# A change to a kernel

A Trainium2 kernel in Tile. Each change is traced through the code before it is run; then its result is given, and at the end why.

## The inputs

From the reference program:

~~~python
D_MODEL = 1024
BATCH = 1
SEQ = 512
DEPTH = 2
GRID_W = 64
PLE_DIM = 256
N_EVEN = (DEPTH + 1) // 2
N_ODD = DEPTH // 2
EPS = 1e-6
RWKV_HEADS = 8
RWKV_HEAD_DIM = 64
RWKV_WIDTH = RWKV_HEADS * RWKV_HEAD_DIM
DECAY_RANK = 64
ICLR_RANK = 64
GATE_RANK = 128
RWKV_SHIFT_COLS = 3 * RWKV_WIDTH + DECAY_RANK + ICLR_RANK
RWKV_COLS = RWKV_SHIFT_COLS + GATE_RANK
RWKV_GN_EPS = 64e-5
HYENA_WIDTH = D_MODEL - RWKV_WIDTH
HYENA_COLS = 3 * HYENA_WIDTH
SHORT_CONV = 3
FILTER_EMB = 17
FILTER_HIDDEN = 64
DECAY_MIN = math.log(1e-2) / 1.5
DECAY_MAX = math.log(1e-2) / 0.3
IN_COLS = RWKV_COLS + HYENA_COLS
NA_HEADS = 16
NA_HEAD_DIM = D_MODEL // NA_HEADS
NA_WIN_ROWS_MAX = 8
NA_WIN_COLS = 16
D_FF = 2816
FFN_CONV = 3
HEAD_DIM = 64
MIX_WIDTH = D_MODEL
N_HEADS_DIL = (MIX_WIDTH // 2) // HEAD_DIM
DIL_CONFIGS = ((128, 1), (512, 4), (2048, 16))
N_HEADS_MLA = (MIX_WIDTH // 2) // HEAD_DIM
MLA_NOPE = HEAD_DIM
MLA_ROPE = HEAD_DIM // 2
MLA_V = HEAD_DIM
Q_LORA = D_MODEL // 4
def setup_inputs(seed=0):
    out = dict(first_inputs(seed))
    for name, value in second_inputs(seed + 1).items():
        if name != "x":
            out[name + "_2"] = value
    return out
def setup_inputs(seed=0):
    import zlib
    import numpy as np
    out = dict(_drawn_inputs(seed))
    spreads = {}
    factors = {'rwkv_w_up': 4.985,
     'rwkv_a0': 4.795,
     'rwkv_k_k': 8.0,
     'rwkv_k_a': 8.0,
     'rwkv_ln_w': 8.0,
     'rwkv_ln_b': 8.0,
     'hy_f_freq': 3.183,
     'na_norm': 8.0,
     'na_q_g': 8.0,
     'na_k_g': 8.0,
     'na_rpb': 6.662,
     'ffn_norm': 3.646,
     'ffn_conv_b': 3.58,
     'ple_norm': 8.0,
     'b_mod_2': 4.707,
     'g_norm_mix_2': 8.0,
     'g_q_dil_2': 8.0,
     'g_k_dil_2': 8.0,
     'g_cq_2': 8.0,
     'w_q_up_2': 3.897,
     'g_ckv_2': 8.0,
     'g_q_nope_2': 23.927,
     'g_q_rope_2': 28.118,
     'g_k_nope_2': 28.326,
     'g_k_rope_2': 26.398,
     'g_norm_mlp_2': 7.566}
    for name, (base, spread) in spreads.items():
        noise = np.random.default_rng([zlib.crc32(name.encode()), seed]).standard_normal(out[name].shape)
        drawn = base * np.exp(spread * noise) if base else spread * noise
        out[name] = jnp.asarray(drawn.astype(out[name].dtype))
    for name, factor in factors.items():
        out[name] = (out[name] * factor).astype(out[name].dtype)
    return out
~~~

## The kernel

This version passes the check below. Parts that the changes do not touch are left out, as marked.

~~~python
import math
from contextlib import ExitStack, contextmanager
import numpy as np
import concourse.bass as bass
import concourse.tile as tile
from concourse import mybir
F32 = mybir.dt.float32
F32R = mybir.dt.float32r
I32 = mybir.dt.int32
AF = mybir.ActivationFunctionType
ALU = mybir.AluOpType
AX = mybir.AxisListType
PSUM = bass.MemoryType.PSUM
P = 128
D = 1024
S = 512
NKD = D // P
DFF = 2816
EPS = 1e-6
# ... lines 20 to 24 left out
        self.cols, self.at = [], {}
# ... lines 26 to 28 left out
        self.at[name] = len(self.cols)
# ... lines 30 to 32 left out
def layout(inp):
# ... lines 34 to 49 left out
    out["na_qk"] = tiles_of(w[:, : 2 * D])
    out["na_v"] = np.ascontiguousarray(
        w[:, 2 * D :].reshape(NKD, P, 2, 512).transpose(2, 0, 1, 3).reshape(16, P, 1, 512)
# ... lines 53 to 55 left out
    vec.add("na_qg", np.tile(a["na_q_g"][0], 2))
    vec.add("na_kg", np.tile(a["na_k_g"][0], 2))
    out["rpb"] = np.ascontiguousarray(np.pad(a["na_rpb"][0].transpose(0, 2, 1), ((0, 0), (8, 8), (0, 0))))
    mask = []
    for c0, k0, n in ((0, 0, 24), (16, 8, 32), (48, 40, 24)):
# ... lines 61 to 63 left out
        mask.append(np.repeat(np.repeat(np.where(ok, 0, -1e30), 8, 0), 8, 1))
# ... lines 65 to 67 left out
    for i in range(2):
# ... lines 69 to 77 left out
        out[f"in_r{i}"] = np.ascontiguousarray(
            np.concatenate([rope, rope[:, sw]], axis=1).reshape(NKD, P, 64).transpose(1, 0, 2)[None]
        )
        out[f"in_v{i}"] = np.ascontiguousarray(w[:, 1024:1536].reshape(NKD, P, 1, 512))
        u = a["w_q_up_2"][i].reshape(256, 8, 96)
        out[f"q_up{i}"] = tiles_of(
# ... lines 84 to 86 left out
        out[f"kn_up{i}"] = tiles_of(np.ascontiguousarray(u[..., :64].reshape(P, 512)))
# ... lines 88 to 96 left out
        vec.add(f"gqr{i}", np.tile(g, 4))
        vec.add(f"gqs{i}", np.tile(g[sw], 4))
# ... lines 99 to 108 left out
    rows = [([2 * j + (p >= 64) for p in range(P)], 64) for j in range(8)]
    rows += [([16] * P, 256), ([17] * P, 128), ([18 if p < 64 else -1 for p in range(P)], 32)]
    rows += [([16 + 4 * j + p // 32 for p in range(P)], 32) for j in range(2)]
    sel = np.zeros((P, len(rows), 32), np.float32)
    cast = np.zeros((64, len(rows), P), np.float32)
    for j, (r, cnt) in enumerate(rows):
# ... lines 115 to 122 left out
    return out, vec.at
def mix_layout(a, out, vec):
# ... lines 125 to 148 left out
    for d, (inc, exc, mid) in enumerate(((i <= j, i < j, i < 32), (i >= j, i > j, i >= 32))):
        for c in (slice(0, 64), slice(64, P)):
# ... lines 151 to 158 left out
    lev.append([m.T for m in lev[0]])
# ... lines 160 to 168 left out
    out["hy_feats"] = np.ascontiguousarray(np.concatenate([t, np.cos(ang64), -np.sin(ang64)], 1).T.astype(f32))
    lo, hi = math.log(1e-2) / 1.5, math.log(1e-2) / 0.3
    deltas = np.abs(np.linspace(lo, hi, 512, dtype=f32))
    decay = np.exp((-t * deltas).astype(np.float64)).astype(f32)
    out["hy_decay"] = np.ascontiguousarray(decay.reshape(4, P, 512).transpose(1, 0, 2))
    n, f = np.arange(S)[:, None], np.arange(S)[None, :]
    th = 2 * math.pi * ((n * f) % (2 * S)) / (2 * S)
    fc, fs = np.cos(th), -np.sin(th)
    fs[:, 0] = (-1.0) ** np.arange(S)
    out["dft_c"], out["dft_s"] = tiles_of(fc.astype(f32)), tiles_of(fs.astype(f32))
# ... lines 179 to 184 stand in the diff
        self.bg = []
        pool = lambda name, **k: ctx.enter_context(tc.tile_pool(name=name, bufs=1, **k))
        self.const = pool("const")
        self.wp = pool("wp")
        self.xp = pool("xp")
        self.dram = pool("dram", space=bass.MemoryType.DRAM)
        nc = self.nc
        self.vecs = self.const.tile([P, ins["vecs"].shape[1]], F32, name="vecs")
# ... lines 193 to 197 left out
        self.weng = nc.gpsimd
# ... lines 199 to 201 left out
    def make_x(self):
        pool = self.ctx.enter_context(self.tc.tile_pool(name="x", bufs=1, side="right"))
        self.x = [pool.tile([P, S], F32, name=f"xr{k}") for k in range(NKD)]
    def load(self):
        self.make_x()
        for k in range(NKD):
            self.nc.scalar.dma_start(self.x[k], self.ins["xT"][:, k])
    def v(self, name, i=0):
        c = self.at[name] + i
        return self.vecs[:, c : c + 1]
# ... lines 212 to 214 left out
    def tmp(self):
        return self.xp.tile([P, S], F32, name="tmp", bufs=3)
    @contextmanager
    def banks(self, **n):
        with self.tc.tile_pool(name="ps", bufs=1, space=PSUM) as self.ps:
            self.nb = n
            yield
    def psum(self, kind="g"):
        return self.ps.tile([P, S], F32, name=f"ps_{kind}", tag=f"ps_{kind}", bufs=self.nb[kind])
    def tick(self, n=1):
        for _ in range(n):
            for g in list(self.bg):
                if next(g, self) is self:
                    self.bg.remove(g)
    def split_weights(self, wd, m, k0, k1):
        nc = self.nc
        n = k1 - k0
        shape = [P, n, wd.shape[3]]
        raw = self.wp.tile(shape, F32, name="raw", tag="raw", bufs=3)
        nc.sync.dma_start(raw, wd[m, :, k0:k1])
        h = self.wp.tile(shape, F32R, name="wh", tag="wh", bufs=self.nw)
        l = self.wp.tile(shape, F32R, name="wl", tag="wl", bufs=self.nw)
        nc.scalar.activation(h, raw, AF.Copy)
        self.weng.tensor_sub(l, raw, h.bitcast(F32))
        return h, l
    def split(self, h, l, src, eng=None):
        nc = self.nc
        nc.scalar.activation(h, src, AF.Copy)
        (eng or nc.vector).tensor_sub(l, src, h.bitcast(F32))
    def mm3(self, out, wh, wl, xh, xl, first, last):
        nc = self.nc
        nc.tensor.matmul(out, wh, xh, start=first, stop=False)
        nc.tensor.matmul(out, wh, xl, start=False, stop=False)
        nc.tensor.matmul(out, wl, xh, start=False, stop=last)
    def gemm(self, wd, ms, xs, evac, k0=0, k1=None, lead=0, tick=1):
        k1 = wd.shape[2] if k1 is None else k1
        ms = list(ms)
        groups = ([ms[:lead]] if lead else []) + [[m] for m in ms[lead:]]
        for g in groups:
            pss = [self.psum() for m in g]
            for c in range(k0, k1, 4):
                n = min(4, k1 - c)
                ws = [self.split_weights(wd, m, c, c + n) for m in g]
                for i in range(n):
                    k = c - k0 + i
                    xh, xl = xs[k]
                    for (h, l), o in zip(ws, pss):
                        self.mm3(o[: wd.shape[3]], h[:, i], l[:, i], xh, xl, k == 0, k == k1 - k0 - 1)
            for m, o in zip(g, pss):
                evac(m, o)
                self.tick(tick)
    def rsqrt(self, out, v, scale, eps, pool, tag, ty=None, op=ALU.add):
        nc = self.nc
        t, y = ty or [pool.tile(list(out.shape), F32, name=f"rs_{c}{tag}", bufs=2) for c in "ty"]
        nc.vector.tensor_scalar(t, v, scale, eps, ALU.mult, op)
        nc.scalar.activation(y, t, AF.Abs_reciprocal_sqrt)
        nc.vector.scalar_tensor_tensor(t, t, -0.5, y, ALU.mult, ALU.mult)
        nc.vector.tensor_mul(t, t, y)
        nc.vector.scalar_tensor_tensor(out, t, 1.5, y, ALU.add, ALU.mult)
# ... lines 274 to 277 left out
    def rms(self, perm=False):
        nc = self.nc
        acc = None
        for k in range(NKD):
            acc = self.add_square(acc, self.xv(k, perm), perm)
        return self.rms_of(acc)
    def add_square(self, acc, x, perm=False):
        nc = self.nc
        sq = self.tmp()
        nc.scalar.activation(self.tv(sq, perm), x, AF.Square)
        if acc is not None:
            nc.gpsimd.tensor_add(sq, sq, acc)
        return sq
    def rms_of(self, acc):
        nc = self.nc
        o = self.psum("a")
# ... lines 294 to 296 left out
        self.rsqrt(rc, o[:, : S // P], 1.0 / D, EPS, self.xp, "n")
        o = self.psum("a")
        for j in range(S // P):
            nc.tensor.matmul(o[:, j * P : (j + 1) * P], rc[:, j : j + 1].to_broadcast([P, P]), self.ident, start=True, stop=True)
        r = self.xp.tile([P, S], F32, name="R", tag="R", bufs=1)
        nc.scalar.activation(r, o, AF.Copy)
        return r, rc
    def scaled_parts(self, g, perm=False):
        nc = self.nc
        return [self.scaled_part(g, k, self.xv(k, perm), perm) for k in range(NKD)]
    def scaled_part(self, g, k, x, perm=False):
# ... lines 308 to 310 left out
        nc.scalar.activation(hv, x, AF.Copy, scale=self.v(g, k))
        nc.vector.scalar_tensor_tensor(lv, x, self.v(g, k), hv.bitcast(F32), ALU.mult, ALU.subtract)
        return h, l
    def ffn(self, i):
# ... lines 315 to 317 left out
        xs = self.scaled_parts(f"ffn_norm{i}")
        R, _ = self.rms()
        with tc.tile_pool(name=f"ffn{i}", bufs=1) as pool:
            def conv(o, m):
                u = pool.tile([P, S], F32, name="u", bufs=3)
                nc.vector.tensor_mul(u, o, R)
# ... lines 324 to 345 left out
    def ple(self, i):
        nc, tc = self.nc, self.tc
        with tc.tile_pool(name=f"ple{i}", bufs=1) as pool:
# ... lines 349 to 353 left out
            xs = self.scaled_parts(f"ple_norm{i}")
            R, _ = self.rms()
# ... lines 356 to 368 left out
    def mod(self):
# ... lines 370 to 376 left out
        self.mpool = self.bgctx.enter_context(self.tc.tile_pool(name="mod", bufs=1))
        self.bg.append(self.mod_steps(act))
        self.edges()
    def mod_steps(self, act):
# ... lines 381 to 383 left out
        def load(n):
            if n < len(steps):
                i, c, k = steps[n]
                ws.append(self.mpool.tile([P, D], F32, name="wmod", tag="wmod", bufs=3))
# ... lines 388 to 415 left out
    def modulated_parts(self, i, c):
        nc = self.nc
        R, _ = self.rms()
        xs = []
# ... lines 420 to 429 left out
    def mlp(self, i):
        nc, tc = self.nc, self.tc
        xs = self.modulated_parts(i, 1)
# ... lines 433 to 449 left out
    def mix(self):
        nc, tc = self.nc, self.tc
        with ExitStack() as ctx:
# ... lines 453 to 460 left out
            xs, acc = [], None
# ... lines 462 to 468 left out
            R, _ = self.rms_of(acc)
            z = {}
            def take(m, o):
                t = zp.tile([P, S + 2], F32, name="z", tag="z", bufs=6)
                nc.gpsimd.memset(t[:, :1], 0.0)
                nc.gpsimd.memset(t[:, S + 1 :], 0.0)
                nc.vector.tensor_mul(t[:, 1 : S + 1], o, R)
                z[m] = t
# ... lines 477 to 490 left out
            rp = ctx.enter_context(tc.tile_pool(name="rwkv", bufs=1, side="right"))
            self.rw_states(rp, c)
            pp = ctx.enter_context(tc.tile_pool(name="rwprep", bufs=1, side="right"))
# ... lines 494 to 505 left out
            fill, prev = filler(), None
            for g in range(8):
# ... lines 508 to 519 left out
                if g == 7:
# ... lines 521 to 523 left out
                    fill = filler2()
# ... lines 525 to 549 left out
    def rw_setup(self, mp):
        nc, ins = self.nc, self.ins
# ... lines 552 to 571 left out
        raw = self.tmp().rearrange("p (a b c) -> p a b c", a=2, b=2)
# ... lines 573 to 606 left out
        gate = [self.xp.tile([P, S], F32R, name="tmp", bufs=3) for i in range(2)]
# ... lines 608 to 613 left out
    def rw_norms(self, mp, c, z):
        nc = self.nc
        ss = self.psum("a")
# ... lines 617 to 621 left out
        c.rs = self.small_rsqrt(ss, mp, "kk", 64.0, 1e-24, ALU.max)
# ... lines 623 to 626 left out
    def rw_prep(self, rp, pp, c, z, p, d):
        nc, ins = self.nc, self.ins
        LOGW = -math.exp(-0.5)
        new = lambda dt=F32: pp.tile([P, S], dt, name="pt", tag="pt", bufs=7)
        raw = pp.tile([P, 2, P], F32, name="upraw", bufs=1)
# ... lines 632 to 643 left out
        sg = new()
        v4 = lambda t: t.rearrange("p (a b) -> p a b", a=4)
        nc.vector.tensor_add(v4(sg), v4(o), w0[:, None, :].to_broadcast([P, 4, P]))
        nc.scalar.activation(sg, sg, AF.Tanh, scale=0.5)
# ... lines 648 to 660 left out
        last, first = (63, 0) if d == 0 else (0, 63)
# ... lines 662 to 665 left out
        nxt, cur = (slice(1, 8), slice(0, 7)) if d == 0 else (slice(0, 7), slice(1, 8))
# ... lines 667 to 677 left out
        nc.scalar.activation(k, a, AF.Identity, scale=c.ka[:, 1, p : p + 1], bias=c.ka[:, 0, p : p + 1])
# ... lines 679 to 710 left out
    def rw_invert(self, rp, c, d, g):
        nc = self.nc
        KR, BK, v = g["KR"], g["BK"], g["v"]
        new = lambda n, b: rp.tile([P, 4, 2, 64], F32, name=n, bufs=b)
# ... lines 715 to 809 left out
    def rw_chain(self, rp, c, g):
# ... lines 811 to 815 left out
        order = range(8) if d == 0 else range(7, -1, -1)
# ... lines 817 to 857 left out
    def rw_out(self, c, p, g, out=None):
# ... lines 859 to 863 left out
        sq, t, gate = self.tmp(), self.tmp(), self.tmp()
# ... lines 865 to 867 left out
        nc.tensor.matmul(o, c.blocks, sq, start=True, stop=True)
# ... lines 869 to 879 left out
    def hy_filter(self, pool):
        nc, ins = self.nc, self.ins
# ... lines 882 to 901 left out
        raw = pool.tile([P, 2], F32, name="altraw")
# ... lines 903 to 905 left out
        for j in range(4):
# ... lines 907 to 909 left out
            for d in range(2):
# ... lines 911 to 914 left out
                sq = pool.tile([P, S], F32, name="sq", bufs=4)
# ... lines 916 to 933 left out
        self.rsqrt(self.hy_n, o[:, :4], 1.0, EPS, pool, "h")
        self.spec = self.dram.tile([2, 4, P, S], F32, name="spec")
        ny = self.psum("c")
# ... lines 937 to 939 left out
        yield
        def store(part, m, o):
            t = pool.tile([P, S], F32, name="pm", bufs=3)
            nc.scalar.activation(t, o, AF.Copy)
            if part == 1 and m == 0:
                nc.scalar.activation(t[:1], ny[:1], AF.Copy)
            nc.gpsimd.dma_start(self.spec[part, m], t)
        for part, wd, parts in ((0, ins["dft_c"], plus), (1, ins["dft_s"], minus)):
            for m in range(4):
                self.gemm(wd, [m], parts, lambda m, o: store(part, m, o), tick=0)
                yield
    def hy_conv(self, pool, xs, R):
        nc = self.nc
        c = {}
        def evac(m, o):
            u = self.tmp()
            nc.vector.tensor_mul(u, o, R)
            part, i = divmod(m, 4)
# ... lines 958 to 964 left out
        for m in range(4):
            for p in (1, 2, 0):
                self.gemm(self.ins["hy_in"], [m + 4 * p], xs, evac)
                yield
    def conv3(self, c, u, w, b, m):
        nc = self.nc
        nc.scalar.activation(c, u, AF.Identity, scale=self.v(f"{w}w1", m), bias=self.v(b, m))
        nc.vector.scalar_tensor_tensor(c[:, 1:], u[:, : S - 1], self.v(f"{w}w0", m), c[:, 1:], ALU.mult, ALU.add)
        nc.vector.scalar_tensor_tensor(c[:, : S - 1], u[:, 1:], self.v(f"{w}w2", m), c[:, : S - 1], ALU.mult, ALU.add)
    def hy_long(self, pool, pp):
# ... lines 975 to 978 left out
        for c in range(4):
            s = t2()
            nc.gpsimd.dma_start(s, self.spill[c])
            o = self.psum()
            for j in range(4):
                nc.tensor.transpose(o[:, j * P : (j + 1) * P], s[:, j * P : (j + 1) * P], self.ident)
            for j in range(4):
                t = slice(c * P, (c + 1) * P)
                self.split(st[j][0][:, t], st[j][1][:, t], o[:, j * P : (j + 1) * P])
        yield
        spec = [self.pair(k) for k in range(NKD)]
        held = {}
        def product(m, i, o):
            t = t2()
            nc.scalar.activation(t, o, AF.Copy)
# ... lines 994 to 997 left out
            kr, ki = self.tmp(), self.tmp()
# ... lines 999 to 1011 left out
            for k, t in ((m, re), (4 + m, a)):
                self.split(*spec[k], t)
        for m in range(4):
            self.gemm(self.ins["dft_c"], [m], st, lambda _, o: product(m, 0, o))
            self.gemm(self.ins["dft_s"], [m], st, lambda _, o: product(m, 1, o))
            yield
        yt = [pt().bitcast(F32) for j in range(4)]
        for m in range(4):
            self.gemm(self.ins["idft"], [m], spec, lambda m, o: nc.scalar.activation(yt[m], o, AF.Copy))
            yield
        outs = []
        for c in range(4):
# ... lines 1024 to 1026 left out
            o = self.psum()
# ... lines 1028 to 1033 left out
            self.split(h, l, s)
            outs.append((h, l))
            if "yb" in self.dbg:
                nc.sync.dma_start(self.dbg["yb"][:, c], s)
        yield outs
    def edges(self):
# ... lines 1040 to 1043 left out
        self.bg.append(self.edge_steps(self.mpool))
    def edge_steps(self, pool):
# ... lines 1046 to 1048 left out
        yield
        for h0 in range(0, 16, 4):
            mst = pool.tile([P, 4, 256], F32, name="mst")
            for i in range(16):
# ... lines 1053 to 1056 left out
                if i % 4 == 3:
                    yield
            nc.scalar.activation(mst, mst, AF.Copy, scale=8.0)
            for h in range(4):
                b = pool.tile([P, 640], F32, name="nb", tag="nb", bufs=2)
# ... lines 1062 to 1064 left out
                yield
    def na(self):
        nc, tc = self.nc, self.tc
        with ExitStack() as ctx:
            pool = ctx.enter_context(tc.tile_pool(name="na", bufs=1))
            raw, rs, sums = {}, {}, {}
            new = lambda: pool.tile([P, S], F32, name="raw", tag="raw", bufs=18)
            vh = [pool.tile([P, D], F32R, name=f"vh{j}") for j in range(4)]
            vl = [pool.tile([P, D], F32R, name=f"vl{j}") for j in range(4)]
            def value(j, o, c):
# ... lines 1075 to 1115 stand in the diff
                nc.vector.tensor_add(x, x, self.tv(o, True))
            es = [[pool.tile([P, P * len(t[4])], F32, name=f"e{b}{j}") for j, t in enumerate(self.TQ)] for b in range(2)]
# ... lines 1118 to 1143 stand in the diff
        nc = self.nc
        bias = pool.tile([P, 640], F32, name="bias", bufs=2)
        nc.sync.dma_start(bias, self.nbias[h])
        qs, kh, kl = self.stacked(q, k, h, pool)
        pth = pool.tile([P, 10, P], F32R, name="pth", bufs=2)
        ptl = pool.tile([P, 10, P], F32R, name="ptl", bufs=2)
        for j, (k0, n, o0, b0, kts) in enumerate(self.TQ):
            o = self.psum("s")
            q = qs[:, j * P : (j + 1) * P]
            nc.tensor.matmul(o[:, :n], q, kh[:, k0 : k0 + n], start=True, stop=False)
# ... lines 1154 to 1160 stand in the diff
            nk = len(kts)
            for t in range(nk):
                nc.tensor.transpose(o[:, t * P : (t + 1) * P], e[:, t * P : (t + 1) * P], self.ident)
            o = o[:, : nk * P].rearrange("p (t c) -> p t c", c=P)
            b = (0, 1, 4, 7)[j]
            b = slice(b, b + 2 * nk - 1, 2)
            nc.scalar.activation(pth[:, b], o, AF.Copy)
            nc.vector.tensor_sub(ptl[:, b], o, pth[:, b].bitcast(F32))
        o = self.psum("o")[:64]
        c = slice(64 * h, 64 * h + 64)
        parts = ((1, 0, 3, 2), (2, 3, 4, 7), (2, 1, 3, 5), (0, 0, 2, 0), (3, 2, 4, 8))
        for i, (k, j0, j1, b) in enumerate(parts):
# ... lines 1173 to 1184 stand in the diff
        nc.sync.dma_start(kh[r2].bitcast(F32), kh[r].bitcast(F32))
        nc.gpsimd.tensor_sub(kl[r], k, kh[r].bitcast(F32))
        nc.sync.dma_start(kl[r2].bitcast(F32), kl[r].bitcast(F32))
# ... lines 1188 to 1200 stand in the diff
        nc = self.nc
        c = self.const
        self.sel = c.tile(list(self.ins["sel"].shape), F32, name="sel")
        nc.sync.dma_start(self.sel, self.ins["sel"])
        self.cast = c.tile(list(self.ins["cast"].shape), F32R, name="cast")
        n = self.cast.shape[1]
        with self.tc.tile_pool(name="setup1", bufs=1) as pool:
            raw = pool.tile([64, n, P], F32, name="castraw")
            nc.sync.dma_start(raw, self.ins["cast"])
            nc.scalar.activation(self.cast, raw, AF.Copy)
    def setup2(self):
        nc = self.nc
        c = self.const2 = self.ctx.enter_context(self.tc.tile_pool(name="const2", bufs=1))
        self.cos = c.tile([P, S], F32, name="cos")
        self.sin = c.tile([P, S], F32, name="sin")
# ... lines 1216 to 1221 left out
        self.bg.append(self.bias_steps(bp, dist, ln))
    def bias_steps(self, pool, dist, ln):
        nc = self.nc
        pi = pool.tile([P, S], I32, name="pi")
        nc.sync.dma_start(pi, self.ins["pos"].to_broadcast([P, S]))
# ... lines 1227 to 1229 left out
        for n, src in (("k", pi), ("q", qi)):
            hi, lo = [pool.tile(list(src.shape), F32, name=f"{n}{i}") for i in range(2)]
            t = pool.tile(list(src.shape), I32, name="ti", bufs=2)
            nc.vector.tensor_scalar(t, src, 12, None, ALU.arith_shift_right)
            nc.vector.tensor_copy(hi, t)
            nc.vector.tensor_scalar(hi, hi, 4096.0, None, ALU.mult)
            t = pool.tile(list(src.shape), I32, name="ti", bufs=2)
            nc.vector.tensor_scalar(t, src, 4095, None, ALU.bitwise_and)
            nc.vector.tensor_copy(lo, t)
            parts += [hi, lo]
            yield
        khi, klo, qhi, qlo = parts
        for j in range(4):
            t = self.tmp()
# ... lines 1244 to 1246 left out
            yield
# ... lines 1248 to 1251 left out
        yield
        nc.scalar.activation(self.sin, ang, AF.Sin, scale=self.v("rope_sign"))
# ... lines 1254 to 1257 left out
        nc.scalar.activation(self.cos, ang, AF.Sin)
        yield
        for h in range(8):
            for j in range(4):
                b = pool.tile([P, S], F32, name="b", tag="b", bufs=2)
                nc.scalar.activation(b, dist[:, j], AF.Copy, scale=-8.0 * 2.0 ** -(h + 1))
                nc.gpsimd.tensor_add(b, b, ln[:, 384 - P * j :][:, :S])
                nc.sync.dma_start(self.dbias[h, j], b)
                yield
    def reduce_turns(self, ang, pool, shape):
        nc = self.nc
        n = pool.tile(shape, F32, name="turns", bufs=2)
        big = 12582912.0
        nc.vector.tensor_scalar(n, ang, 1 / (2 * math.pi), big, ALU.mult, ALU.add)
        nc.vector.tensor_scalar(n, n, -big, None, ALU.add)
        rest = 2 * math.pi
        for bits in (5, 13, 21, None):
            part = rest if bits is None else math.floor(rest * 2.0**bits) / 2.0**bits
            rest -= part
            nc.vector.scalar_tensor_tensor(ang, n, -part, ang, ALU.mult, ALU.add)
        nc.vector.tensor_scalar(ang, ang, 3.1415925, -3.1415925, ALU.min, ALU.max)
# ... lines 1279 to 1288 stand in the diff
        return rs
    def cast_rows(self, rs, j, kind="a"):
        o = self.psum(kind)
        self.nc.tensor.matmul(o, self.cast[:, j], rs, start=True, stop=True)
        return o
    def by_token(self, wd, xs, put):
        nk = len(xs)
        for js in ([[j] for j in range(4)] if nk == 1 else [range(4)]):
            pss = [self.psum() for _ in js]
            for k in range(nk):
                if k or not js[0]:
                    wh, wl = self.split_weights(wd, k, 0, 1)
                xh, xl = xs[k]
                for j, o in zip(js, pss):
                    t = slice(j * P, (j + 1) * P)
                    self.mm3(o, xh[:, t], xl[:, t], wh[:, 0], wl[:, 0], k == 0, k == nk - 1)
            for j, o in zip(js, pss):
                put(j, o)
                self.tick()
    def values(self, wd, xs, pool):
        vs = []
        def put(j, o):
            h = pool.tile([P, S], F32R, name="vh", tag="vh", bufs=8)
            l = pool.tile([P, S], F32R, name="vl", tag="vl", bufs=8)
            self.split(h, l, o)
            vs.append((h, l))
        self.by_token(wd, xs, put)
        return vs
    def head(self, scores, scale, vs, col, pool, put):
        nc = self.nc
        out = self.psum("o")[:64]
        for half in range(2):
            pth = pool.tile([P, 2, 4, P], F32R, name="pth", bufs=2)
            ptl = pool.tile([P, 2, 4, P], F32R, name="ptl", bufs=2)
            for jj in range(2):
                s, mx = scores(2 * half + jj)
                e = pool.tile([P, S], F32, name="e", bufs=3)
                self.probabilities(e, s, mx, scale, pool, nc.scalar if jj else nc.vector)
                o = self.psum("t")
                for k in range(4):
                    nc.tensor.transpose(o[:, k * P : (k + 1) * P], e[:, k * P : (k + 1) * P], self.ident)
                nc.scalar.activation(pth[:, jj], o, AF.Copy)
                nc.vector.tensor_sub(ptl[:, jj], o, pth[:, jj].bitcast(F32))
            w = slice(half * 256, half * 256 + 256)
            for k, (vh, vl) in enumerate(vs):
                v = slice(col, col + 64)
                self.mm3(out[:, w], vh[:, v], vl[:, v], pth[:, :, k], ptl[:, :, k], k == 0, k == 3)
        put(out)
    def attn(self, i):
        nc, tc = self.nc, self.tc
        with ExitStack() as ctx:
            pool = ctx.enter_context(tc.tile_pool(name=f"attn{i}", bufs=1))
# ... lines 1341 to 1353 stand in the diff
                ss = self.psum("a")
                self.gemm(self.ins[f"in_f{i}"], range(3), xs, lambda m, o: take(m, o, pat[m], ss, m == 0), lead=3)
                self.gemm(self.ins[f"in_r{i}"], [0], xs, lambda m, o: take("r", o, 10, ss, rows=64))
                self.gemm(self.ins[f"in_f{i}"], range(3, 11), xs, lambda m, o: take(m, o, pat[m], ss, False, m == 10))
                rs = self.small_rsqrt(ss, pool, "A")
                vs = self.values(self.ins[f"in_v{i}"], xs, pool)
                def normed(name, j, g, k):
                    h, l = self.pair(k)
                    o = self.cast_rows(rs, j)
                    t = raw.pop(name)
                    nc.vector.scalar_tensor_tensor(t, t, g, o, ALU.mult, ALU.mult)
                    self.split(h, l, t, nc.gpsimd)
                    return h, l
                cq = [normed(m, 8, self.v(f"gcq{i}", m), 5 + m) for m in range(2)]
                ckv = [normed(2, 9, self.v(f"gckv{i}"), 7)]
            ctx.enter_context(self.banks(g=2, a=1, s=2, t=2, o=1))
            outs = {k: self.pair(k) for k in range(4)}
            def put(h, o):
                oh, ol = outs[h // 2]
                r = slice(64 * (h % 2), 64 * (h % 2) + 64)
                nc.scalar.activation(oh[r], o, AF.Copy)
                nc.vector.tensor_sub(ol[r], o, oh[r].bitcast(F32))
            mla = {}
            def prepare():
                ss = self.psum("a")
# ... lines 1379 to 1409 stand in the diff
                for _ in range(2):
                    next(fill, None)
            for _ in fill:
                pass
# ... lines 1414 to 1431 stand in the diff
            g = self.v(f"gkr{i}")
            nc.vector.scalar_tensor_tensor(t[:32], kr[:32], g[:32], self.cos[:32], ALU.mult, ALU.mult)
            nc.vector.scalar_tensor_tensor(t[32:64], kr[32:64], g[32:64], self.sin[32:64], ALU.mult, ALU.mult)
            krot = self.tmp()[:32]
            nc.vector.tensor_add(krot, t[:32], t[32:64])
# ... lines 1437 to 1476 stand in the diff
                self.gemm(self.ins[f"out2{i}"], [h], first, add, 0, 4)
            self.gemm(self.ins[f"out2{i}"], range(NKD), [outs[k] for k in range(4, NKD)], add, 4, NKD)
    def store(self):
        for k in range(NKD):
            self.nc.sync.dma_start(self.out[:, k], self.x[k])
STAGES = "mix mod ffn.0 ple.0 drain na setup2 ffn.1 drain ple.1 attn.0 mlp.0 attn.1 mlp.1".split()
def body(ctx, tc, ins, at, out, stages=None, dbg=None):
    net = Net(ctx, tc, ins, at, out)
    net.dbg = dbg or {}
    for s in stages or STAGES:
        name, *args = s.split(".")
# ... lines 1488 to 1490 left out
def kernel(**inputs):
    import concourse.bacc as bacc
    from concourse.bass_utils import run_bass_kernel_spmd
    arrays, at = layout(inputs)
    nc = bacc.Bacc("TRN2", target_bir_lowering=False, num_devices=1)
    ins = {
        n: nc.dram_tensor(f"in_{n}", v.shape, mybir.dt.from_np(v.dtype), kind="ExternalInput").ap()
        for n, v in arrays.items()
    }
    out = nc.dram_tensor("out_xT", (P, NKD, S), F32, kind="ExternalOutput").ap()
    with tile.TileContext(nc, schedule_with_timeline_sim=True) as tc, ExitStack() as ctx:
        body(ctx, tc, ins, at, out)
# ... lines 1503 to 1505 left out
~~~

## The check

Each version is built for the chip and then run in the instruction-level simulator with its race detector on. The run must end, and the outputs must be finite and agree with the reference within bounds. A version can fail by a data race, a semaphore race, a deadlock, NaN or inf, wrong values, a read of memory that it has not written, or a refusal by the build. The simulator fills memory that was never written with NaN and refuses most reads of bytes that still belong to an earlier tile. Tile gives a tile its slot at its first write; tiles of one tag take their slots in the order in which the code first writes them, while other ready work may be reordered; a deadlock over slots is found when the kernel is built.

## Change 1, to the kernel above

~~~diff
--- before.py
+++ after.py
@@ -179,6 +179,7 @@
     wt = np.where(np.arange(S) == 0, 1.0, 2.0)[:, None] / (2 * S)
     out["idft"] = tiles_of(np.concatenate([wt * fc.T, wt * fs.T], 0).astype(f32))
     out["alt"] = np.tile(((-1.0) ** np.arange(P)).astype(f32)[:, None], (1, 2))
+HD = 10
 class Net:
     def __init__(self, ctx, tc, ins, at, out):
         self.tc, self.nc, self.ins, self.at, self.out = tc, tc.nc, ins, at, out
@@ -1075,41 +1076,50 @@
                 h, l = vh[j][:, c], vl[j][:, c]
                 nc.scalar.activation(h, o, AF.Copy, scale=rc[:, j : j + 1])
                 nc.vector.scalar_tensor_tensor(l, o, rc[:, j : j + 1], h.bitcast(F32), ALU.mult, ALU.subtract)
+            order = lambda b: [m + w for m in range(4 * b, 4 * b + 4) for w in (0, 8)]
+            def take(m, o):
+                w, p = divmod(m, 8)
+                b, j = p // 4, 4 * w + p % 4
+                if j == 0:
+                    sums[b] = self.psum("a")
+                t = new()
+                nc.vector.tensor_mul(t, o, R)
+                raw[m] = t
+                sq = self.tmp()
+                nc.scalar.activation(sq, t, AF.Square)
+                self.head_sums(sums[b], j, sq, j == 0, j == 7)
+                if j == 7:
+                    rs[b] = self.small_rsqrt(sums[b], pool, f"{b}")
             with self.banks(g=5, a=3):
                 xs = self.scaled_parts("na_norm", True)
                 R, rc = self.rms(True)
-                def take(m, o):
-                    w, h = divmod(m, 8)
-                    if h == 0:
-                        sums[w] = self.psum("a")
-                    t = new()
-                    nc.vector.tensor_mul(t, o, R)
-                    raw[m] = t
-                    sq = self.tmp()
-                    nc.scalar.activation(sq, t, AF.Square)
-                    self.head_sums(sums[w], h, sq, h == 0, h == 7)
-                    if h == 7:
-                        rs[w] = self.small_rsqrt(sums[w], pool, f"{w}")
-                self.gemm(self.ins["na_qk"], [m + w for m in range(8) for w in (0, 8)], xs, take, lead=4)
-                self.by_token(self.ins["na_v"][:8], xs, lambda j, o: value(j, o, slice(0, 512)))
+                self.gemm(self.ins["na_qk"], order(0), xs, take, lead=4)
             ctx.enter_context(self.banks(g=2, a=1, s=2, t=2, o=1))
+            def values(q):
+                pss = [self.psum() for _ in range(2)]
+                at = [o[:, c : c + 256] for o in pss for c in (0, 256)]
+                wd = self.ins["na_v"][8 * (q // 2) : 8 * (q // 2) + 8, :, :, 256 * (q % 2) : 256 * (q % 2) + 256]
+                for k in range(NKD):
+                    wh, wl = self.split_weights(wd, k, 0, 1)
+                    xh, xl = xs[k]
+                    for j, o in enumerate(at):
+                        t = slice(j * P, (j + 1) * P)
+                        for i, (a, b) in enumerate(((xh, wh), (xl, wh), (xh, wl))):
+                            nc.tensor.matmul(
+                                o, a[:, t], b[:, 0], start=k + i + j % 2 == 0,
+                                stop=k == NKD - 1 and i == 2 and j % 2 == 1,
+                            )
+                    if k % 2:
+                        yield
+                for j, o in enumerate(at):
+                    value(j, o, slice(256 * q, 256 * q + 256))
             def rest():
-                for q in (2, 3):
-                    pss = [self.psum() for _ in range(2)]
-                    at = [o[:, c : c + 256] for o in pss for c in (0, 256)]
-                    for k in range(NKD):
-                        wh, wl = self.split_weights(self.ins["na_v"][8 * (q // 2) + k :, :, :, 256 * (q % 2) :][:, :, :, :256], 0, 0, 1)
-                        for j, o in enumerate(at):
-                            t = slice(j * P, (j + 1) * P)
-                            xh, xl = xs[k]
-                            for i, (a, b) in enumerate(((xh, wh), (xl, wh), (xh, wl))):
-                                nc.tensor.matmul(
-                                    o, a[:, t], b[:, 0], start=k + i + j % 2 == 0, stop=k == NKD - 1 and i == 2 and j % 2 == 1
-                                )
-                        if k % 2:
-                            yield
-                    for j, o in enumerate(at):
-                        value(j, o, slice(256 * q, 256 * q + 256))
+                yield from values(1)
+                for m in order(1):
+                    self.gemm(self.ins["na_qk"], [m], xs, take)
+                    yield
+                yield from values(2)
+                yield from values(3)
             outs = []
             def add(m, o):
                 x = self.xv(m, True)
@@ -1118,26 +1128,28 @@
             for e2 in es:
                 for e in e2:
                     nc.gpsimd.memset(e, 0.0)
+            for _ in values(0):
+                pass
             fill = rest()
-            self.weng = nc.vector
             for h in range(16):
-                m, r = h // 2, slice(64 * (h % 2), 64 * (h % 2) + 64)
-                if h % 2 == 0:
-                    outs.append([new().bitcast(F32R) for _ in range(2)])
-                    for name, w, g in ((m, 0, "na_qg"), (8 + m, 1, "na_kg")):
-                        o = self.cast_rows(rs[w], m)
-                        nc.vector.scalar_tensor_tensor(raw[name], raw[name], self.v(g), o, ALU.mult, ALU.mult)
-                o = self.na_head(h, raw[m], raw[8 + m], vh, vl, es[h % 2], pool)
-                oh, ol = outs[m]
-                nc.scalar.activation(oh[r], o, AF.Copy)
-                nc.vector.tensor_sub(ol[r], o, oh[r].bitcast(F32))
+                with tc.high_priority(offset=0):
+                    m, r = h // 2, slice(64 * (h % 2), 64 * (h % 2) + 64)
+                    if h % 2 == 0:
+                        outs.append([new().bitcast(F32R) for _ in range(2)])
+                        for name, j, g in ((m, m % 4, "na_qg"), (8 + m, 4 + m % 4, "na_kg")):
+                            o = self.cast_rows(rs[m // 4], j, "s")
+                            nc.vector.scalar_tensor_tensor(raw[name], raw[name], self.v(g), o, ALU.mult, ALU.mult)
+                    o = self.na_head(h, raw[m], raw[8 + m], vh, vl, es[h % 2], pool)
+                    oh, ol = outs[m]
+                    nc.scalar.activation(oh[r], o, AF.Copy)
+                    nc.vector.tensor_sub(ol[r], o, oh[r].bitcast(F32))
                 if h < 8:
-                    next(fill, None)
+                    for _ in range(2):
+                        next(fill)
                 else:
                     for _ in fill:
                         pass
                     self.gemm(self.ins["na_out"], [h - 8], outs[:4], add, 0, 4)
-            self.weng = nc.gpsimd
             self.gemm(self.ins["na_out"], range(NKD), outs[4:], add, 4, NKD)
     TQ = [(0, 192, 0, 64, (0, 1)), (64, 256, 192, 0, (0, 1, 2)), (192, 256, 192, 0, (1, 2, 3)), (320, 192, 448, 0, (2, 3))]
     def na_head(self, h, q, k, vh, vl, es, pool):
@@ -1154,7 +1166,7 @@
             nc.tensor.matmul(o[:, :n], q, kl[:, k0 : k0 + n], start=False, stop=True)
             e = es[j]
             ev = e[:, k0 - P * kts[0] :][:, :n]
-            mx = pool.tile([P, 1], F32, name="mx", bufs=6)
+            mx = pool.tile([P, 1], F32, name="mx", bufs=8)
             nc.vector.tensor_tensor_reduce(ev, o[:, :n], bias[:, o0 : o0 + n], 1.0, -3e38, ALU.add, ALU.max, mx)
             self.probabilities(ev, ev, mx, 0.125, pool, nc.scalar if j % 2 else nc.vector)
             o = self.psum("t")
@@ -1173,12 +1185,12 @@
             b = slice(b, b + j1 - j0)
             self.mm3(o[:, j0 * P : j1 * P], vh[k][:, c], vl[k][:, c], pth[:, b], ptl[:, b], i == 0, i == 4)
         return o
-    def stacked(self, q, k, h, pool):
+    def stacked(self, q, k, h, pool, bufs=6):
         nc = self.nc
         r = slice(64 * (h % 2), 64 * (h % 2) + 64)
         r2 = slice(64, P) if h % 2 == 0 else slice(0, 64)
         q, k = q[r], k[r]
-        qs, kh, kl = [pool.tile([P, S], F32R, name="hd", tag="hd", bufs=6) for _ in range(3)]
+        qs, kh, kl = [pool.tile([P, S], F32R, name="hd", tag="hd", bufs=bufs) for _ in range(3)]
         nc.scalar.activation(qs[r], q, AF.Copy)
         nc.gpsimd.tensor_sub(qs[r2], q, qs[r].bitcast(F32))
         nc.scalar.activation(kh[r], k, AF.Copy)
@@ -1188,13 +1200,15 @@
         return qs, kh, kl
     def probabilities(self, e, s, mx, scale, pool, eng):
         nc = self.nc
-        nb = pool.tile([P, 1], F32, name="nb", bufs=6)
+        nb = pool.tile([P, 1], F32, name="nb", bufs=8)
         nc.vector.tensor_scalar(nb, mx, -scale, None, ALU.mult)
-        sm = pool.tile([P, 1], F32, name="sm", bufs=6)
+        sm = pool.tile([P, 1], F32, name="sm", bufs=8)
         nc.scalar.activation(e, s, AF.Exp, scale=scale, bias=nb, accum_out=sm)
         nc.vector.reciprocal(sm, sm)
         if eng is nc.scalar:
             nc.scalar.activation(e, e, AF.Copy, scale=sm)
+        elif eng is nc.gpsimd:
+            eng.tensor_mul(e, e, sm.to_broadcast(list(e.shape)))
         else:
             eng.tensor_scalar(e, e, sm, None, ALU.mult)
     def setup1(self):
@@ -1279,10 +1293,19 @@
     def head_sums(self, o, j, sq, first, last):
         k = sq.shape[0]
         self.nc.tensor.matmul(o[:32], self.sel[:k, j], sq, start=first, stop=last)
-    def small_rsqrt(self, o, pool, tag, scale=1.0, eps=EPS, op=ALU.add):
+    def small_rsqrt(self, o, pool, tag, scale=1.0, eps=EPS, op=ALU.add, eng=None):
         nc = self.nc
         t, y = self.tmp()[:32], self.tmp()[:32]
-        self.rsqrt(y, o[:32], scale, eps, pool, "s", (t, y), op)
+        if eng is None:
+            self.rsqrt(y, o[:32], scale, eps, pool, "s", (t, y), op)
+        else:
+            n = self.tmp()[:32]
+            nc.vector.tensor_scalar(t, o[:32], scale, eps, ALU.mult, op)
+            nc.scalar.activation(y, t, AF.Abs_reciprocal_sqrt)
+            eng.tensor_mul(t, t, y)
+            eng.tensor_mul(n, t, y)
+            eng.tensor_scalar(n, n, -0.5, 1.5, ALU.mult, ALU.add)
+            eng.tensor_mul(y, y, n)
         rs = pool.tile([64, S], F32R, name=f"rs{tag}")
         nc.scalar.activation(rs[:32], y, AF.Copy)
         nc.vector.tensor_sub(rs[32:], y, rs[:32].bitcast(F32))
@@ -1341,13 +1364,16 @@
             raw = {}
             new = lambda: pool.tile([P, S], F32, name="raw", tag="raw", bufs=16)
             pat = {0: 8, 1: 8, 2: 9} | {3 + m: m for m in range(8)}
-            def take(name, o, j=None, sums=None, first=False, last=False, rows=P):
+            def take(name, o, j=None, sums=None, first=False, last=False, rows=P, late=False):
                 t = new()
                 nc.scalar.activation(t[:rows], o[:rows], AF.Copy)
                 raw[name] = t
                 if j is not None:
                     sq = self.tmp()
-                    nc.scalar.activation(sq[:rows], o[:rows], AF.Square)
+                    if late:
+                        nc.gpsimd.tensor_mul(sq, t, t)
+                    else:
+                        nc.scalar.activation(sq[:rows], o[:rows], AF.Square)
                     self.head_sums(sums, j, sq[:rows], first, last)
             with self.banks(g=6, a=2):
                 xs = self.modulated_parts(i, 0)
@@ -1379,31 +1405,36 @@
                 pat = {m: m for m in range(4)} | {4: 11, 5: 12}
                 for m in range(8):
                     self.gemm(
-                        self.ins[f"q_up{i}"], [m], cq, lambda m, o: take(f"q{m}", o, pat.get(m), ss, m == 0)
+                        self.ins[f"q_up{i}"], [m], cq, lambda m, o: take(f"q{m}", o, pat.get(m), ss, m == 0, late=True)
                     )
                     yield
                 for m in range(4):
                     self.gemm(
-                        self.ins[f"kn_up{i}"], [m], ckv, lambda m, o: take(f"k{m}", o, 4 + m, ss, False, m == 3)
+                        self.ins[f"kn_up{i}"], [m], ckv, lambda m, o: take(f"k{m}", o, 4 + m, ss, False, m == 3, late=True)
                     )
                     yield
-                mla["rs"] = self.small_rsqrt(ss, pool, "B")
+                mla["rs"] = self.small_rsqrt(ss, pool, "B", eng=nc.gpsimd)
                 mla["vs"] = self.values(self.ins[f"v_up{i}"], ckv, pool)
-            fill = prepare()
-            for h in range(8):
-                m, r = h // 2, slice(64 * (h % 2), 64 * (h % 2) + 64)
+            def ready(h):
+                m = h // 2
                 if h % 2 == 0:
                     for name, j, g in ((3 + m, m, "gq"), (7 + m, 4 + m, "gk")):
-                        o = self.cast_rows(rs, j, "s")
+                        o = self.cast_rows(rs, j, "g")
                         nc.vector.scalar_tensor_tensor(raw[name], raw[name], self.v(f"{g}{i}"), o, ALU.mult, ALU.mult)
-                qs, kh, kl = self.stacked(raw[3 + m], raw[7 + m], h, pool)
+                return self.stacked(raw[3 + m], raw[7 + m], h, pool, HD)
+            fill = prepare()
+            nxt = ready(0)
+            for h in range(8):
+                qs, kh, kl = nxt
+                if h < 7:
+                    nxt = ready(h + 1)
                 def scores(j):
                     b = pool.tile([P, S], F32, name="b", bufs=3)
                     nc.sync.dma_start(b, self.dbias[h, j])
                     o = self.psum("s")
                     nc.tensor.matmul(o, qs[:, j * P : (j + 1) * P], kh, start=True, stop=False)
                     nc.tensor.matmul(o, qs[:, j * P : (j + 1) * P], kl, start=False, stop=True)
-                    mx = pool.tile([P, 1], F32, name="mx", bufs=6)
+                    mx = pool.tile([P, 1], F32, name="mx", bufs=8)
                     nc.vector.tensor_tensor_reduce(b, o, b, 1.0, -3e38, ALU.add, ALU.max, mx)
                     return b, mx
                 self.head(scores, 0.125, vs, 64 * h, pool, lambda o: put(h, o))
@@ -1414,18 +1445,18 @@
             rsb, vs = mla["rs"], mla["vs"]
             outs.update({k: self.pair(k) for k in range(4, NKD)})
             cg, sg = new(), new()
-            nc.vector.tensor_scalar(cg, self.cos, self.v(f"gqr{i}"), None, ALU.mult)
-            nc.vector.tensor_scalar(sg, self.sin, self.v(f"gqs{i}"), None, ALU.mult)
+            nc.scalar.activation(cg, self.cos, AF.Copy, scale=self.v(f"gqr{i}"))
+            nc.scalar.activation(sg, self.sin, AF.Copy, scale=self.v(f"gqs{i}"))
             rot = []
             for j in range(2):
                 x1, x2 = raw.pop(f"q{4 + j}"), raw.pop(f"q{6 + j}")
-                nc.vector.tensor_mul(x1, x1, cg)
+                nc.gpsimd.tensor_mul(x1, x1, cg)
                 nc.gpsimd.tensor_mul(x2, x2, sg)
                 nc.gpsimd.tensor_add(x1, x1, x2)
                 o = self.cast_rows(rsb, 11 + j)
                 nc.vector.tensor_mul(x1, x1, o)
                 xh, xl = x2.bitcast(F32R), new().bitcast(F32R)
-                self.split(xh, xl, x1)
+                self.split(xh, xl, x1, nc.gpsimd)
                 rot.append((xh, xl))
             kr = raw.pop("r")
             t = self.tmp()
@@ -1437,40 +1468,46 @@
             o = self.cast_rows(rs, 10)
             nc.vector.tensor_mul(krot, krot, o[:32])
             own, shared, rows = (slice(0, 64), slice(64, P)), (slice(64, 96), slice(0, 32)), (slice(0, 96), slice(0, P))
-            keys = [[pool.tile([P, S], F32R, name=f"key{b}{j}") for j in range(2)] for b in range(2)]
+            keys = [[pool.tile([P, S], F32R, name="hd", tag="hd", bufs=HD) for j in range(2)] for b in range(2)]
             for b in range(2):
                 nc.scalar.activation(keys[b][0][shared[b]], krot, AF.Copy)
                 nc.vector.tensor_sub(keys[b][1][shared[b]], krot, keys[b][0][shared[b]].bitcast(F32))
                 if b:
                     for t in keys[b]:
-                        nc.vector.memset(t[32:64].bitcast(F32), 0.0)
+                        nc.gpsimd.memset(t[32:64].bitcast(F32), 0.0)
             def add(m, o):
                 nc.vector.scalar_tensor_tensor(
                     self.x[m], o, self.mods[i][:, 2, m : m + 1], self.x[m], ALU.mult, ALU.add
                 )
-            first = [outs[k] for k in range(4)]
-            for h in range(8):
+            def prepared(h):
                 m, b = h // 2, h % 2
                 r, r2 = own[b], shared[b]
                 if b == 0:
                     for name, g, j in ((f"q{m}", "gqn", m), (f"k{m}", "gkn", 4 + m)):
-                        o = self.cast_rows(rsb, j)
+                        o = self.cast_rows(rsb, j, "a")
                         nc.vector.scalar_tensor_tensor(raw[name], raw[name], self.v(f"{g}{i}"), o, ALU.mult, ALU.mult)
-                query = [pool.tile([P, S], F32R, name="hd", tag="hd", bufs=6) for _ in range(2)]
+                query = [pool.tile([P, S], F32R, name="hd", tag="hd", bufs=HD) for _ in range(2)]
                 key = keys[b]
                 for t, name in ((query, f"q{m}"), (key, f"k{m}")):
                     nc.scalar.activation(t[0][r], raw[name][r], AF.Copy)
                     nc.gpsimd.tensor_sub(t[1][r], raw[name][r], t[0][r].bitcast(F32))
                 for t, src in zip(query, rot[h // 4]):
-                    nc.sync.dma_start(t[r2].bitcast(F32), src[32 * (h % 4) : 32 * (h % 4) + 32].bitcast(F32))
+                    src = src[32 * (h % 4) : 32 * (h % 4) + 32]
+                    nc.sync.dma_start(t[r2].bitcast(F32), src.bitcast(F32))
                     if b:
                         nc.gpsimd.memset(t[32:64].bitcast(F32), 0.0)
-                qh, ql, kh, kl = [t[rows[b]] for t in query + key]
+                return [t[rows[b]] for t in query + key]
+            first = [outs[k] for k in range(4)]
+            nxt = prepared(0)
+            for h in range(8):
+                qh, ql, kh, kl = nxt
+                if h < 7:
+                    nxt = prepared(h + 1)
                 def scores(j):
                     o = self.psum("s")
                     t = slice(j * P, (j + 1) * P)
                     self.mm3(o, qh[:, t], ql[:, t], kh, kl, True, True)
-                    mx = pool.tile([P, 1], F32, name="mx", bufs=6)
+                    mx = pool.tile([P, 1], F32, name="mx", bufs=8)
                     nc.vector.tensor_reduce(mx, o, AX.X, ALU.max)
                     return o, mx
                 self.head(scores, 96.0**-0.5, vs, 64 * h, pool, lambda o: put(8 + h, o))
~~~

### Trace

1. The diff, in order.
 - `HD = 10`: module constant.
 - `na`: `take` and the order of `na_qk` are regrouped into two batches of eight row blocks; `sums[b]`, `rs[b]` are now per batch. `values(q)` becomes a generator in 256-column quarters; `rest()` runs quarter 1, batch 1, quarters 2 and 3.
 - The head loop is wrapped in `tc.high_priority(offset=0)`, the cast uses kind "s", `weng` stays gpsimd, and `next(fill)` has no default.
 - `mx`, `nb`, `sm` go from 6 to 8 bufs.
 - `stacked` takes `bufs`; `probabilities` gains a gpsimd arm.
 - `small_rsqrt` gains `eng`.
 - `attn`: `take(late=)`, `ready(h)` one head ahead, `keys` moved into tag "hd", `prepared(h)` one head ahead, several ops moved to gpsimd.

2. `order(0)`: m = 0, 8, 1, 9, 2, 10, 3, 11. In `take`, `divmod(m, 8)` gives w and p; b = p // 4 and j = 4w + p % 4. The j sequence is 0, 4, 1, 5, 2, 6, 3, 7, so j == 0 comes first (start) and j == 7 last (stop). Batch 1 has m = 4, 12, ..., 7, 15: j = 0, 4, ..., 3, 7. `self.sel[:k, j]` for j below 8 selects rows 2j and 2j+1 with count 64. The head loop reads `raw[m]` with j = m % 4 and `raw[8 + m]` with 4 + m % 4, which matches what take wrote. Closes.

3. Banks of batch 0: g=5, a=3 is 8 banks; lead=4 takes four g. `self.rms` takes two a, `sums[0]` the third. After the pool closes, g=2, a=1, s=2, t=2, o=1 is 8 banks. `rs[0]` is built inside `take`, so nothing reads `sums[0]` later.

4. Is the batch-1 sum group safe in the single "a" bank? `sums[1] = self.psum("a")` opens at m=4 and closes after m=15. Does anything else take "a" in between? `cast_rows(rs[m // 4], j, "s")` now uses "s". `na_head` uses "s", "t", "o"; `edges` and `mod` steps run by `tick` are mostly unseen, but a "drain" stage stands before "na". No printed path takes "a" within the span.

5. Filler count. `values` yields when k is odd: k = 1, 3, 5, 7, four per quarter. `rest` yields 4 + 8 + 4 + 4 = 20 times. Heads 0 to 7 each call `next(fill)` twice: 16 calls, fewer than 20, so no StopIteration. At h = 8 the remainder is drained.
 When is `rs[1]` first read? At h = 8, m = 4. Batch 1 occupies calls 5 to 12 of the generator, with the fill calls ending at call 16 after h = 7. So `raw[4..7]`, `raw[12..15]` and `rs[1]` exist by then.

6. When is each value quarter first read? Head h reads columns 64h to 64h+63; quarter 0 serves heads 0 to 3, and `for _ in values(0): pass` completes before the loop. Quarter 1's evacuation happens after its fourth yield, on call 5. Heads 0, 1, 2 make calls 1 to 6, so quarter 1 is traced before head 3, and head 4 is its first reader. Calls 1-4 are quarter 1; the gemms m=4.. yield at calls 5 to 12; quarter 2 yields at 13 to 16 (after h = 6 and h = 7). Its evacuation and quarter 3 come where? At h = 8, the order in the code is `na_head(8)` first, then `for _ in fill: pass` in the else.
 Head 8 reads c = slice(512, 576), which is quarter 2, columns 512 to 767.

7. Test of that. Call 13 resumes after the yield behind the eighth gemm (call 12), enters `values(2)`, and yields at k=1. Calls 14, 15, 16 yield at k = 3, 5, 7. Count again from the start: call 1 yields at k=1 of quarter 1, 2 at k=3, 3 at k=5, 4 at k=7. Call 5 runs quarter 1's `value` lines, then gemm m=4, then yields. Calls 5 to 12 are the eight gemms. Calls 13 to 16 are quarter 2's yields. The last yield of quarter 2 stands before `for j, o in enumerate(at): value(...)`, so the writes of `vh[j][:, 512:768]` need a 17th call.
 Heads 0 to 7 make exactly 16 calls. The 17th comes from `for _ in fill` in the else branch of h = 8, textually after `self.na_head(8, ...)`.

8. Does anything else write those columns before head 8? The removed line `self.by_token(self.ins["na_v"][:8], ..., slice(0, 512))` covered only 0 to 511. In the old version, quarters 2 and 3 gave 8 yields, the ninth of which was absent: calls 1-4 quarter 2, call 5 evacuated quarter 2, calls 5-8 quarter 3, whose evacuation came at h = 8's drain. Head 8 to 11 there read quarter 2 (done on call 5); quarter 3 was first read by head 12. So the old code was ordered; the new one is not for quarter 2.
 `na_head` for h = 8 reads `vh[k][:, c]` in `self.mm3(o[...], vh[k][:, c], vl[k][:, c], ...)`, with c = 512:576. Tile tracks dependencies in traced order, so this matmul is a reader ahead of the writer: it has no write to wait for, and the later `value` waits on it.

9. What do those bytes hold? `vh` and `vl` are `pool.tile([P, D], ...)` from the fresh "na" pool, one tile per j. Only columns 0 to 511 have been written at that point, by quarters 0 and 1. Columns 512 to 575 were either never written or hold an earlier pool's data, since ffn, ple and mix pools opened and closed before. Either way the simulator refuses the read, or NaN arises from it. Can `high_priority` alter this? It changes scheduling priority, not the traced dependency; with the read traced first, the scheduler keeps it before the overlapping write.

10. The remaining places. `raw` in `na`: 16 raw tiles plus 2 per head pair against 18 bufs; `outs` pairs are allocated from `new()` as raws are dead. At h=0 two are taken with 8 raw: 10. By h = 6, 16 raw and 8 outs would be 24 writes against 18 slots, and the slots return in order of release: raw 0 and 8 are released after head 1. Batch 1 writes eight more at calls 5 to 12, heads 2 to 5. The first releases match the order of first writes, so this appears to close.

11. `small_rsqrt` with `eng`: `t`, `y`, `n` are three "tmp" tiles against 3 bufs; gpsimd reads SBUF only, and `o` is read by vector. `y·(1.5 − 0.5·t·y²)` is formed correctly. `take(late=True)` squares the SBUF copy `t`, full rows. Legal.

12. `attn` "hd" with HD=10: `ready(h+1)` holds 3 for h and 3 for h+1, within 10. Later, four `keys` stay live, plus two queries for each of two heads: 8. `prepared(h+1)` writes `keys[b]` of the other parity, whose reader, head h-1, is already traced. `cast_rows(rsb, j, "a")` uses the one free bank. The 32-row memset of `t[32:64]` precedes no own-rows write in `slice(64, P)`. Closes.

13. Forecast: the deciding fault is the one in steps 7 to 9, met on every schedule: head 8's value matmul reads columns 512 to 575 of `vh` and `vl`, whose write is traced after it. The first failure is expected to be a refused read of unwritten or foreign bytes; NaN is the next form it could take.

Verdict before the run: it reads memory that it has not written, or goes out of bounds (chance of passing: 4 in 100).

### Result

The version read memory that it had not written, or went out of bounds.

~~~text
RuntimeError: Attempt to read data for sbuf tensor vh1_10407 (id: 1737) accessed memory that's potentially conflicting with
  - wmod_9968 (line 388, 
~~~

## Trying a fix

Steps 7 to 9 found it. The refused read of `vh1` fits `parts` in head 8, whose first entry has k = 1; the conflicting bytes are `wmod`'s, line 388; the message is cut there. A repair can supply call 17 before head 8.

~~~diff
--- before.py
+++ after.py
@@ -1145,5 +1145,5 @@
                     nc.vector.tensor_sub(ol[r], o, oh[r].bitcast(F32))
                 if h < 8:
-                    for _ in range(2):
+                    for _ in range(2 + (h == 7)):
                         next(fill)
                 else:
~~~

Call 17 now runs after head 7: it writes columns 512 to 767 and stops at the first yield of quarter 3, so heads 8 to 11 have a writer. Quarter 3 is drained after head 8, before head 12. It holds both "g" banks across head 8, which takes only "s", "t" and "o". The generator has 20 yields, so 17 calls cannot exhaust it. The main risk is a fault in `attn` that this one hid. Chance of passing: 85 in 100.

The patched version passed the check.

The pass confirms that call 17, traced after head 7, gives head 8 its writer: the patch cures the fault. It does not test the "g" bank reasoning alone, and the patched version was not run on a chip. Nothing of the change is taken back; quarter 2's evacuation and the start of quarter 3 only move ahead of head 8 in the code. Moving the last yield of `values` behind its `value` loop would, by the same count, put the evacuation on call 16.

## Why change 1 failed

A read is ordered only after writes that stand before it in the code, so a tile's columns need their writer traced first. The message shows the refused read, and the code order shows that its writer stands after it. Before the change one call a head sufficed, because quarter 2 was the first work in `rest()` and was evacuated on call 5. A chip would multiply stale bytes and give wrong output (not run).

The trace in hindsight. Step 7 decided it, by counting the calls; steps 8 and 9 carried it to the refused read, and all three hold. The result settles step 9's open point: the bytes conflicted with another tile, `wmod`, so the read was refused. Step 8 is right about the earlier kernel: quarter 3's evacuation, at the h = 8 drain, came before head 12. Step 4 rested partly on left-out code for the background steps. Step 12's last point is wrong as worded: the memset of `keys[1]` does stand before the own-rows writes of `prepared(1)`, but it covers rows 32 to 63 and they cover rows 64 to 127, so nothing is overwritten. Steps 10 to 12 raised doubts that closed; the pass of the patched version, which keeps those lines, is consistent with them.

To carry over. When work is moved into a generator drained a fixed number of steps per loop trip, count the calls up to the statement after the last yield, and compare that with the first trip that reads what it writes.
